# A change to a kernel

A Trainium2 kernel in raw Bass. Each change is traced through the code before it is run; then its result is given, and at the end why.

## The inputs

From the reference program:

~~~python
D_MODEL = 1024
BATCH = 1
SEQ = 512
DEPTH = 2
N_META = 16
GRID_W = 64
EPS = 1e-6
MLA_HEADS = D_MODEL // 128
MLA_NOPE = 64
MLA_ROPE = 32
MLA_V = 64
MLA_Q_RANK = D_MODEL // 4
MLA_KV_RANK = D_MODEL // 8
ROPE_THETA = 10000.0
Q_BLOCK = 128
NAT_HEADS = D_MODEL // 128
NAT_DIM = 64
WIN_ROWS = 8
WIN_COLS = 16
HY_WIDTH = D_MODEL // 2
HY_ORDER = 2
HY_SHORT = 3
HY_BANDS = 16
HY_EMB = 1 + 2 * HY_BANDS
HY_FFN = 64
HY_DIRS = 2
HY_TARGET = 1e-2
HY_MIN_RATE = math.log(1.0 / HY_TARGET) / 1.5
HY_MAX_RATE = math.log(1.0 / HY_TARGET) / 0.3
CF_WIDTH = D_MODEL // 2
CF_KERNEL = 31
MOE_GROUPS = 4
MOE_EXPERTS = 8
MOE_TOPK = 2
MOE_HIDDEN = D_MODEL // 4
A_IN_SIZES = (MLA_Q_RANK, MLA_KV_RANK, MLA_ROPE, NAT_HEADS * NAT_DIM, NAT_HEADS * NAT_DIM, NAT_HEADS * NAT_DIM)
A_OUT_WIDTH = MLA_HEADS * MLA_V + NAT_HEADS * NAT_DIM
C_IN_WIDTH = (HY_ORDER + 1) * HY_WIDTH + 2 * CF_WIDTH
C_OUT_WIDTH = HY_WIDTH + CF_WIDTH
~~~

The reference program's inputs, by name, type and shape:

~~~text
x: float32 [1, 512, 1024]
meta_tokens: float32 [16, 1024]
norm_mix: float32 [2, 1024]
norm_ffn: float32 [2, 1024]
norm_final: float32 [1024]
a_w_in: float32 [1, 1024, 1952]
mla_q_norm: float32 [1, 256]
mla_w_uq: float32 [1, 256, 768]
mla_kv_norm: float32 [1, 128]
mla_w_ukv: float32 [1, 128, 1024]
nat_rpb: float32 [1, 8, 15, 31]
a_w_out: float32 [1, 1024, 1024]
c_w_in: float32 [1, 1024, 2560]
hy_short_w: float32 [1, 3, 1536]
hy_short_b: float32 [1, 1536]
hy_ffn_w1: float32 [1, 33, 64]
hy_ffn_b1: float32 [1, 64]
hy_ffn_w2: float32 [1, 64, 64]
hy_ffn_b2: float32 [1, 64]
hy_ffn_w3: float32 [1, 64, 2048]
hy_sin_freq: float32 [1, 64]
hy_log_decay: float32 [1, 2, 2, 512]
hy_bias: float32 [1, 2, 512]
cf_dw_w: float32 [1, 31, 512]
cf_dw_b: float32 [1, 512]
cf_ln_g: float32 [1, 512]
cf_ln_b: float32 [1, 512]
c_w_out: float32 [1, 1024, 1024]
moe_w_group: float32 [2, 1024, 4]
moe_b_group: float32 [2, 4]
moe_w_router: float32 [2, 4, 1024, 8]
moe_b_router: float32 [2, 4, 8]
moe_w1: float32 [2, 4, 8, 1024, 256]
moe_w3: float32 [2, 4, 8, 1024, 256]
moe_w2: float32 [2, 4, 8, 256, 1024]
~~~

## The kernel

This version passes the check below. Parts that the changes do not touch are left out, as marked.

~~~python
import math
from contextlib import ExitStack
import numpy as np
import concourse.bass as bass
from concourse import mybir
F32 = mybir.dt.float32
I32 = mybir.dt.int32
ALU = mybir.AluOpType
ACT = mybir.ActivationFunctionType
AX = mybir.AxisListType
P = 128
D = 1024
KC = D // P
META = 16
SEQ = 512
T = META + SEQ
HT = T // 2
NT = 5
EPS = 1e-6
HEADS = 8
NOPE, ROPE, VD = 64, 32, 64
QK = NOPE + ROPE
QR, KVR = 256, 128
# ... lines 24 to 30 stand in the diff
HYC = HYW // P
CFK = 31
PAD31 = CFK // 2
HY_EMB, HY_FFN = 33, 64
NFFT = 2 * T
NF = T + 1
FC = 5
# ... lines 38 to 43 left out
def time_cols(t):
    return slice(META + P * t, META + P * t + P) if t < 4 else slice(0, META)
def tile_cols(t):
    return slice(P * t, P * t + rows_of(t))
class Chain:
    def __init__(self, sem):
        self.sem, self.n = sem, 0
    def link(self, eng, ins):
        self.n += 1
        ins.then_inc(self.sem, 1)
        eng.wait_ge(self.sem, self.n)
def build(nc, A):
    top = ExitStack()
    def sem(name):
        return top.enter_context(nc.semaphore(name))
    reused = {}
    def sem_again(name):
        if name not in reused:
            reused[name] = sem(name)
        return reused[name]
    def clear(*sems):
        for s in sems:
            nc.gpsimd.sem_clear(s)
    def scope_alloc(scope):
        def alloc(name, shape, dt=F32):
            return scope.enter_context(nc.sbuf_tensor(name, shape, dt))
        return alloc
    with top:
        sb = scope_alloc(top)
        ps = top.enter_context(nc.psum_tensor("ps", [P, 8, 512], F32))
        flat = ps[:, :, :].rearrange("p a b -> p (a b)")
        def pair(s, rows=slice(0, P)):
            return ps[rows, 2 * s:2 * s + 2, 0:HT]
        def halves(ap):
            return ap.rearrange("p (a b) -> p a b", a=2)
        h = sb("h", [P, NT, D])
        ident = sb("ident", [P, P])
        ones = sb("ones", [P, P])
# ... lines 82 to 110 stand in the diff
            s_tp, s_ea, s_ed = sem_again("norm_turned"), sem_again("norm_act_copied"), sem_again("norm_dve_copied")
            with ExitStack() as scope:
                al = scope_alloc(scope)
                gbc = al(f"{tag}_gbc", [P, D])
                ssq, ms, rt, rs = (al(f"{tag}_{n}", [P, NT]) for n in ("ssq", "ms", "rt", "rs"))
                with nc.Block() as block:
                    @block.sync
                    def _(sp):
                        sp.dma_start(gbc[:, :], gain).then_inc(s_gain, 16)
# ... lines 120 to 155 left out
                    def _(pe):
                        if yT is None:
                            return
                        for t in range(NT):
                            r = rows_of(t)
                            pe.wait_ge(s_xn, t + 1)
                            xc = xn[0:r, t, :].rearrange("p (q c) -> p c q", c=KC)
                            for half in range(2):
                                if t == 4:
                                    pe.wait_ge(s_ed if half else s_ea, 1)
                                bank = (2 * t + half) % 8
                                for c in range(4):
                                    last = pe.transpose(ps[:, bank, c * P:c * P + r], xc[:, 4 * half + c, :], ident[0:r, 0:r])
                                last.then_inc(s_tp, 1)
            clear(s_gain, s_set, s_sq, s_ms, s_rt, s_xn, s_tp, s_ea, s_ed)
# ... lines 171 to 183 stand in the diff
                        for k in range(KC):
                            last = pe.matmul(ps[0:rows_of(t), j % 8, :], chunk(k)[:, cols(t)], wo[:, k, n * 512:(n + 1) * 512],
                                             start=k == 0, stop=k == KC - 1)
# ... lines 187 to 220 stand in the diff
            lat, late, val = al(tag + "later", [P, P]), al(tag + "later_e", [NE, NE]), al(tag + "valid", [P, NT])
            f4, f8, erow, ecol, xrow = al(tag + "f4", [P, 4]), al(tag + "f8", [P, 8]), al(tag + "erow", [P, NE]), \
                al(tag + "ecol", [NE, 1]), al(tag + "xrow", [NE, NX])
# ... lines 224 to 233 left out
            s_ld, s_lg, s_ga, s_ex, s_M, s_cum, s_nt, s_base, s_ind, s_xe = sems(
# ... lines 235 to 239 left out
            with nc.Block() as block:
# ... lines 241 to 244 left out
                def _(sp):
                    for dst, name in loads:
                        sp.dma_start(dst, A[name]).then_inc(s_ld, 16)
# ... lines 248 to 270 left out
                def _(act):
                    act.wait_ge(s_ga, 1)
                    act.activation(g4[:, :, :], m4[:, :, :], ACT.Exp).then_inc(s_ex, 1)
                    act.wait_ge(s_ga, 2)
                    act.activation(col(EE), col(TMP), ACT.Exp).then_inc(s_ex, 1)
                @block.vector
                def _(dve):
# ... lines 278 to 336 left out
                    dve.tensor_scalar(ntb[:, :], ones[0:NE, :], nt[:, 0:1], None, ALU.mult).then_inc(s_nt, 1)
# ... lines 338 to 348 left out
                    for k, (rk, ex, b) in enumerate(((RK0, EX0, B0), (RK1, EX1, B1))):
                        tt(pr[:, :, :], OH[:, k, :, :], ps[:, 7, 0:NE].unsqueeze(1).to_broadcast([P, NT, NE]), ALU.mult)
                        reduce(col(b), pr[:, :, :], ALU.add)
                        ts(col(b), col(b), float(CAP), float((NE - 1) * CAP), ALU.mult, ALU.add)
                        ts(col(ex), col(ex), float(CAP), None, ALU.mult)
                        ts(col(LT), col(rk), float(CAP), None, ALU.is_lt)
                        tt(col(TMP), col(ex), col(b), ALU.subtract)
                        tt(col(TMP), col(TMP), col(LT), ALU.mult)
                        tt(col(TMP), col(TMP), col(b), ALU.add)
                        tt(col(TM2), col(TMP), col(rk), ALU.add)
                        do(dve.tensor_copy(posi[:, k, :], col(TM2)))
# ... lines 360 to 587 stand in the diff
                            dve.scalar_tensor_tensor(out=h[0:r, t, :], in0=yg[0:r, n, :], scalar=gate[0:r, k, t:t + 1],
# ... lines 589 to 598 stand in the diff
            Vn = al("Vn", [P, NT, HEADS * VD])
            with ExitStack() as scope:
                al = scope_alloc(scope)
                yT = al("yT_a", [P, KC, T])
                with ExitStack() as s2:
                    xn = scope_alloc(s2)("xn_a", [P, NT, D])
                    norm_phase("nrm0", A["norm_mix0"], xn, yT)
# ... lines 606 to 610 left out
                s_w = [sem(f"a1_w{j}_loaded") for j in range(R)]
                s_wnv, s_job, s_ea, s_ed = sem("a1_wnv_loaded"), sem("a1_product"), sem("a1_act_copied"), sem("a1_dve_copied")
                with ExitStack() as s2:
# ... lines 614 to 616 left out
                    with nc.Block() as block:
                        @block.sync
                        def _(sp):
                            for j in range(NJ):
                                if j >= R:
                                    sp.wait_ge(s_job, j - R + 1)
                                sp.dma_start(wr[:, j % R, :, :], A["wa"][j]).then_inc(s_w[j % R], 16)
                                if j == R - 1:
                                    sp.dma_start(wnv[:, :, :], A["wnv"]).then_inc(s_wnv, 16)
# ... lines 626 to 652 left out
                        def _(act):
                            for j in range(0, NJ + NT, 2):
                                copy_out(j, act, act.copy, s_ea)
                        @block.vector
                        def _(dve):
                            for j in range(1, NJ + NT, 2):
                                copy_out(j, dve, dve.tensor_copy, s_ed)
                with ExitStack() as s2:
# ... lines 661 to 677 left out
                    with nc.Block() as block:
                        @block.sync
                        def _(sp):
                            for dst, name in ((wuq[:, :, :], "wuq"), (wsw[:, :, :], "wsw"), (wkn[:, :], "wkn"), (wv[:, :], "wv"),
                                              (gl[:, :], "gl"), (rc[:, :], "rope_cos"), (rsn[:, :], "rope_sin")):
                                sp.dma_start(dst, A[name]).then_inc(s_ld, 16)
# ... lines 684 to 707 left out
                        def _(pool):
                            pool.wait_ge(s_kr, 1)
                            for g in range(HEADS):
                                pool.tensor_copy(kT[NOPE:QK, g, :], kr[NOPE:QK, :]).then_inc(s_kc, 1)
                            pool.wait_ge(s_kc, HEADS)
# ... lines 713 to 752 left out
                        def _(act):
                            act.wait_ge(s_ms, 2)
                            act.activation(sq[:, 0:2, :], mr[:, :, :], ACT.Sqrt).then_inc(s_rt, 1)
                            for g in range(HEADS):
                                act.wait_ge(s_q, g + 1)
                                act.copy(halves(qT[0:NOPE, g, :]), pair(2 * (g % 2), slice(0, NOPE))).then_inc(s_qa, 1)
                            for g in range(HEADS + NT):
                                act.wait_ge(s_k, g + 1)
                                if g < HEADS:
                                    act.copy(halves(kT[0:NOPE, g, :]), pair(g % 4, slice(0, NOPE))).then_inc(s_ka, 1)
# ... lines 763 to 770 stand in the diff
                al = scope_alloc(scope)
                Pb = al("Pb", [P, 2, NT, T])
                PT = al("PT", [P, 2, NT, T])
                tb = al("tb", [P, HEADS, 14, GRID_W])
                mk = al("mk", [P, GRID_W])
                mx, ng, sm, rc = (al(f"at_{n}", [P, 10]) for n in ("mx", "ng", "sm", "rc"))
                s_tb, s_bias, s_sc, s_ng, s_ex, s_rc, s_pn, s_tr, s_te, s_pv, s_me = (sem(f"at_{n}") for n in (
                    "table_loaded", "bias_ready", "scores", "max_ready", "exps", "reciprocal", "normed",
                    "turned", "turned_copied", "pv", "merged"))
                s_cl = sem("at_meta_cleared")
# ... lines 781 to 787 left out
                with nc.Block() as block:
                    @block.sync
                    def _(sp):
                        sp.dma_start(tb[:, :, :, :], A["nat_table"]).then_inc(s_tb, 16)
# ... lines 792 to 797 stand in the diff
                            if n < STEPS:
                                g, t = divmod(n, NT)
                                s, r = n % 2, rows_of(t)
                                if n >= 2:
                                    pe.wait_ge(s_ex, n - 1)
                                if g < HEADS:
                                    for k in range(2):
                                        last = pe.matmul(ps[0:r, 2 * s + k, 0:HT], qT[0:QK, g, time_cols(t)],
# ... lines 806 to 814 left out
                                last.then_inc(s_sc, 1)
# ... lines 816 to 841 left out
                    def _(dve):
# ... lines 843 to 847 left out
                        for n in range(STEPS + LAG):
                            if n < STEPS:
# ... lines 850 to 860 left out
                                else:
# ... lines 862 to 870 left out
                                    cols = T if t < 4 else META
# ... lines 872 to 890 left out
                    def _(act):
                        for n in range(STEPS + PVLAG + NT):
                            if n < STEPS:
# ... lines 894 to 898 left out
                                if g < HEADS:
                                    if t == 0 and g >= 2:
                                        act.wait_ge(s_tr, NT * (g - 1))
                                    act.activation(halves(prob(n)), pair(n % 2, slice(0, r)), ACT.Exp, bias=ng[0:r, b:b + 1],
                                                   scale=MLA_SCALE, accum_out=sm[0:r, b:b + 1]).then_inc(s_ex, 1)
                                else:
                                    row = prob(n)[:, 0:T if t < 4 else META]
                                    act.activation(row, row, ACT.Exp, bias=ng[0:r, b:b + 1],
                                                   accum_out=sm[0:r, b:b + 1]).then_inc(s_ex, 1)
                            m = n - LAG - NT
                            if m >= 0 and m % NT == 0 and m // NT < NH:
# ... lines 910 to 912 left out
                                act.copy(halves(mT[o:o + 64, g // 2, :]), pair(3, slice(o, o + 64))).then_inc(s_me, 1)
                    @block.gpsimd
                    def _(pool):
                        for n in range(STEPS):
                            g, t = divmod(n, NT)
                            b = n % 10
# ... lines 919 to 926 stand in the diff
            glu = al("glu", [P, HYC, T + 2 * PAD31])
            cc = al("cc", [P, HYC, T])
            with ExitStack() as scope:
                al = scope_alloc(scope)
                yT = al("yT_c", [P, KC, T])
                with ExitStack() as s2:
                    xn = scope_alloc(s2)("xn_c", [P, NT, D])
# ... lines 934 to 938 left out
                sg = al("c1_sigmoid", [P, 2, T])
                sw = al("short_w", [P, NHY, 3])
                sbias = al("short_b", [P, NHY])
                s_w = [sem(f"c1_w{j}_loaded") for j in range(R)]
                s_ld, s_pad, s_job, s_ea, s_ed, s_cv = (sem(f"c1_{n}") for n in (
                    "short_loaded", "pads_set", "product", "act_copied", "gated", "short_done"))
                with nc.Block() as block:
                    @block.sync
                    def _(sp):
                        sp.dma_start(sw[:, :, :], A["short_w"]).then_inc(s_ld, 16)
                        sp.dma_start(sbias[:, :], A["short_b"]).then_inc(s_ld, 16)
                        for j in range(NJ):
                            if j >= R:
                                sp.wait_ge(s_job, j - R + 1)
                            sp.dma_start(wr[:, j % R, :, :], A["wc"][j]).then_inc(s_w[j % R], 16)
# ... lines 954 to 1009 left out
            with ExitStack() as scope:
# ... lines 1011 to 1013 left out
                CD = al("CD", [P, 2 * FC, HYW])
# ... lines 1015 to 1020 left out
                w3 = al("w3f", [HY_FFN, 4, HYW])
                feat = al("feat", [HY_EMB, T])
                w1 = al("w1f", [HY_EMB, HY_FFN])
                w2 = al("w2f", [HY_FFN, HY_FFN])
# ... lines 1025 to 1034 left out
                s_tp, s_zt, s_sp, s_se, s_ab, s_cx, s_iv, s_z, s_dw = (sem(f"c2_{n}") for n in (
# ... lines 1036 to 1038 left out
                with nc.Block() as block:
# ... lines 1040 to 1044 left out
                    def _(sp):
                        for dst, name in small:
                            sp.dma_start(dst, A[name]).then_inc(s_ld, 16)
                        sp.dma_start(dft[:, :, :], A["dft"]).then_inc(s_ld2, 16)
                        sp.dma_start(idft[:, :, :], A["idft"]).then_inc(s_ld2, 16)
# ... lines 1050 to 1136 left out
                    def _(dve):
# ... lines 1138 to 1163 left out
                        for o in range(2):
# ... lines 1165 to 1181 left out
                            for m in range(FC):
                                bank = 2 * (m % 2)
# ... lines 1184 to 1189 left out
                                C, Dm = CD[:, m, :], CD[:, FC + m, :]
# ... lines 1191 to 1206 left out
            with ExitStack() as scope:
                al = scope_alloc(scope)
                wo = al("wo_c", [P, KC, D])
                s_wo = sem("c5_w_loaded")
                with ExitStack() as s2:
# ... lines 1212 to 1216 left out
                    with nc.Block() as block:
                        @block.sync
                        def _(sp):
                            sp.dma_start(lg[:, :, :], A["ln_gb"]).then_inc(s_ld, 16)
                            load_out_weights(sp, wo, A["c_w_out"], s_wo)
                        @block.tensor
                        def _(pe):
                            for n in range(2):
                                for c in range(HYC):
                                    last = pe.matmul(ps[:, n, 0:HT], ones[:, :], cc[:, c, n * HT:(n + 1) * HT], start=c == 0, stop=c == HYC - 1)
                            last.then_inc(s_s1, 1)
                            pe.wait_ge(s_sq, 1)
                            for n in range(2):
                                for c in range(HYC):
                                    last = pe.matmul(ps[:, 2 + n, 0:HT], ones[:, :], sq[:, c, n * HT:(n + 1) * HT], start=c == 0, stop=c == HYC - 1)
                            last.then_inc(s_s2, 1)
                        @block.vector
                        def _(dve):
# ... lines 1235 to 1238 left out
                            dve.tensor_tensor(sq[:, :, :], cc[:, :, :], cc[:, :, :], ALU.mult).then_inc(s_sq, 1)
# ... lines 1240 to 1243 left out
                            dve.tensor_tensor(cc[:, :, :], cc[:, :, :], bc, ALU.mult).then_inc(s_xc, 1)
                        @block.scalar
                        def _(act):
                            act.wait_ge(s_ms, 1)
                            act.activation(rt[:, :], mu[:, :], ACT.Sqrt).then_inc(s_rt, 1)
                            act.wait_ge(s_ld, 16)
                            act.wait_ge(s_xc, 1)
                            for c in range(HYC):
# ... lines 1252 to 1259 stand in the diff
            s_out = sem("output_stored")
            with nc.Block() as block:
                @block.sync
                def _(sp):
                    for t in range(4):
                        sp.dma_start(A["out"][0, P * t:P * t + P, :], xn[:, t, :]).then_inc(s_out, 16)
                    sp.wait_ge(s_out, 64)
# ... lines 1267 to 1272 stand in the diff
    c, s = np.cos(ang), np.sin(ang)
    t["rope_cos"] = np.tile(np.concatenate([c, c]), (4, 1))
    t["rope_sin"] = np.tile(np.concatenate([-s, s]), (4, 1))
# ... lines 1276 to 1310 left out
def lay_out(x):
    a = dict(tables())
    by_chunk = lambda w: w.reshape(P, KC, -1, P).transpose(2, 0, 1, 3)
    cols = lambda v: v.reshape(-1, P).T
# ... lines 1315 to 1334 left out
    half, qc = np.divmod(np.arange(P), GRID_W)
# ... lines 1336 to 1371 left out
~~~

## The check

Each version is built for the chip and then run in the instruction-level simulator with its race detector on. The run must end, and the outputs must be finite and agree with the reference within bounds. A version can fail by a data race, a semaphore race, a deadlock, NaN or inf, wrong values, a read of memory that it has not written, or a refusal by the build. The simulator fills memory that was never written with NaN and refuses most reads of bytes that still belong to an earlier tile.

## Change 1, to the kernel above

~~~diff
--- before.py
+++ after.py
@@ -24,7 +24,8 @@
 WIN_ROWS, WIN_COLS, GRID_W = 8, 16, 64
 GROUPS, EXPERTS, HID = 4, 8, 256
 NE = GROUPS * EXPERTS
-CAP = 96
+CAP = 64
+RING = 4
 NX = (2 * T - 1) // CAP
 SLOTS = (NE + NX) * CAP
 HYW = 512
@@ -82,29 +83,23 @@
         dve_chain, act_chain = Chain(sem("dve_chain")), Chain(sem("act_chain"))
         xs = nc.dram_tensor("xs_rows", [SLOTS, D], F32).ap()
         ys = nc.dram_tensor("ys_rows", [SLOTS, D], F32).ap()
-        s_in, s_one, s_zero, s_clear = sem("inputs_loaded"), sem("ones_set"), sem("zeros_set"), sem("slots_cleared")
-        with ExitStack() as scope:
-            zeros = scope_alloc(scope)("zeros", [CAP, D])
-            with nc.Block() as block:
-                @block.sync
-                def _(sp):
-                    sp.dma_start(h[:, 0:4, :], A["x"].rearrange("b (t p) d -> p (b t) d", p=P)).then_inc(s_in, 16)
-                    sp.dma_start(h[0:META, 4, :], A["meta_tokens"]).then_inc(s_in, 16)
-                    sp.dma_start(ident[:, :], A["ident"]).then_inc(s_in, 16)
-                    sp.wait_ge(s_in, 48)
-                @block.vector
-                def _(dve):
-                    dve.memset(zeros[:, :], 0.0).then_inc(s_zero, 1)
-                    dve.memset(ones[:, :], 1.0).then_inc(s_one, 1)
-                    dve.wait_ge(s_one, 1)
-                @block.scalar
-                def _(act):
-                    act.wait_ge(s_zero, 1)
-                    for n in range(SLOTS // CAP):
-                        act.dma_start(xs[n * CAP:(n + 1) * CAP, :], zeros[:, :]).then_inc(s_clear, 16)
-                    for n in range(NE, NE + NX):
-                        act.dma_start(ys[n * CAP:(n + 1) * CAP, :], zeros[:, :]).then_inc(s_clear, 16)
-                    act.wait_ge(s_clear, 16 * (NE + 2 * NX))
+        s_in, s_one, s_clear = sem("inputs_loaded"), sem("ones_set"), sem("slots_cleared")
+        with nc.Block() as block:
+            @block.sync
+            def _(sp):
+                sp.dma_start(h[:, 0:4, :], A["x"].rearrange("b (t p) d -> p (b t) d", p=P)).then_inc(s_in, 16)
+                sp.dma_start(h[0:META, 4, :], A["meta_tokens"]).then_inc(s_in, 16)
+                sp.dma_start(ident[:, :], A["ident"]).then_inc(s_in, 16)
+                sp.wait_ge(s_in, 48)
+            @block.vector
+            def _(dve):
+                dve.memset(ones[:, :], 1.0).then_inc(s_one, 1)
+                dve.wait_ge(s_one, 1)
+        def clear_slots(eng):
+            rows = [xs[n:n + P, :] for n in range(0, SLOTS, P)] + [ys[n:n + P, :] for n in range(NE * CAP, SLOTS, P)]
+            for r in rows:
+                eng.dma_start(r, A["zeros"]).then_inc(s_clear, 16)
+            eng.wait_ge(s_clear, 16 * len(rows))
         def norm_phase(tag, gain, xn, yT):
             s_gain, s_set, s_sq, s_ms, s_rt, s_xn = (sem_again(f"norm_{n}") for n in (
                 "gain_loaded", "ssq_set", "squares_summed", "mean_ready", "root_ready", "xn_ready"))
@@ -171,13 +166,16 @@
         def load_out_weights(sp, wo, w, s_wo):
             for k in range(KC):
                 sp.dma_start(wo[:, k, :], w[k * P:(k + 1) * P, :]).then_inc(s_wo, 16)
-        def out_phase(tag, chunk, wo, s_wo, cols):
+        def out_phase(tag, chunk, wo, s_wo, cols, tiles, prefetch):
             s_job, s_add = sem(f"{tag}_product"), sem(f"{tag}_added")
             with nc.Block() as block:
+                @block.sync
+                def _(sp):
+                    prefetch(sp)
                 @block.tensor
                 def _(pe):
                     pe.wait_ge(s_wo, 16 * KC)
-                    for j in range(2 * NT):
+                    for j in range(2 * tiles):
                         t, n = divmod(j, 2)
                         if j >= 8:
                             pe.wait_ge(s_add, j - 7)
@@ -187,34 +185,51 @@
                         last.then_inc(s_job, 1)
                 @block.vector
                 def _(dve):
-                    for j in range(2 * NT):
+                    for j in range(2 * tiles):
                         t, n = divmod(j, 2)
                         r = rows_of(t)
                         hh = h[0:r, t, n * 512:(n + 1) * 512]
                         dve.wait_ge(s_job, j + 1)
                         dve.tensor_tensor(hh, hh, ps[0:r, j % 8, :], ALU.add).then_inc(s_add, 1)
-                    dve.wait_ge(s_add, 2 * NT)
-        def moe_phase(L):
+                    dve.wait_ge(s_add, 2 * tiles)
+        def expert_weights(L, ring_scope):
             W = [A[n][L].rearrange("g e a b -> (g e) a b") for n in ("moe_w1", "moe_w3", "moe_w2")]
             W1, W3 = (w.rearrange("e (p c) f -> e p c f", c=KC) for w in W[0:2])
             W2 = W[2].rearrange("e (p c) n -> e p c n", c=2)
+            def ral(name, shape):
+                return ring_scope.enter_context(nc.sbuf_tensor(f"m{L}_{name}", shape, F32, side="right"))
+            w1, w3, w2 = ral("w1", [P, RING, KC, HID]), ral("w3", [P, RING, KC, HID]), ral("w2", [P, RING, 2, D])
+            s_w13 = [sem_again(f"moe_w13_{r}") for r in range(RING)]
+            s_w2 = [sem_again(f"moe_w2_{r}") for r in range(RING)]
+            def load_w13(sp, e, r, sm=None):
+                sp.dma_start(w1[:, r, :, :], W1[e]).then_inc(sm or s_w13[r], 16)
+                sp.dma_start(w3[:, r, :, :], W3[e]).then_inc(sm or s_w13[r], 16)
+            def load_w2(sp, e, r, sm=None):
+                sp.dma_start(w2[:, r, :, :], W2[e]).then_inc(sm or s_w2[r], 16)
+            def prefetch(sp):
+                for r in range(RING):
+                    load_w13(sp, r, r)
+                    load_w2(sp, r, r)
+            return w1, w3, w2, s_w13, s_w2, load_w13, load_w2, prefetch
+        def moe_phase(L, weights, ring_scope, tiles):
             tag = f"m{L}_"
             def sems(*names):
                 return [sem_again("moe_" + n) for n in names]
             with ExitStack() as moe:
                 al = scope_alloc(moe)
-                xn = al(tag + "xn", [P, NT, D])
                 gate = al(tag + "gate", [P, 2, NT])
                 posi = al(tag + "posi", [P, 2, NT], I32)
                 xe = al(tag + "extra", [1, NX + 1], I32)
                 with ExitStack() as scope:
                     al = scope_alloc(scope)
+                    xn = al(tag + "xn", [P, NT, D])
                     yT = al(tag + "yT", [P, KC, T])
                     norm_phase(f"nrm{2 * L + 1}", A[f"norm_ffn{L}"], xn, yT)
                     route_phase(L, tag, sems, al, yT, gate, posi, xe)
-                scatter_phase(tag, xn, posi)
-                expert_phase(tag, sems, W1, W3, W2, xe)
-                combine_phase(tag, sems, gate, posi)
+                    scatter_phase(tag, xn, posi, tiles)
+                expert_phase(tag, sems, weights, xe)
+                ring_scope.close()
+                combine_phase(tag, sems, gate, posi, tiles)
         def route_phase(L, tag, sems, al, yT, gate, posi, xe):
             NL = GROUPS + NE
             wr, br = al(tag + "wr", [P, KC, NL]), al(tag + "br", [P, NL])
@@ -360,228 +375,221 @@
                     dve.wait_ge(s_xe, 1)
                     do(dve.tensor_copy(xe[:, :], ps[0:1, 6, 0:NX + 1]))
             clear(s_ld, s_lg, s_ga, s_ex, s_M, s_cum, s_nt, s_base, s_ind, s_xe)
-        def scatter_phase(tag, xn, posi):
+        def scatter_phase(tag, xn, posi, tiles):
             s_sc = sem(tag + "rows_scattered")
             with nc.Block() as block:
                 @block.gpsimd
                 def _(pool):
-                    for t in range(NT):
+                    for t in range(tiles):
                         for k in range(2):
                             r = rows_of(t)
                             pool.indirect_dma_start(xs[:, :], bass.IndirectOffsetOnAxis(posi[0:r, k, t:t + 1], 0),
                                                     xn[0:r, t, :], None).then_inc(s_sc, 16)
-                    pool.wait_ge(s_sc, 2 * NT * 16)
-        def expert_phase(tag, sems, W1, W3, W2, xe):
+                    pool.wait_ge(s_sc, 2 * tiles * 16)
+        def expert_phase(tag, sems, weights, xe):
+            w1, w3, w2, s_w13, s_w2, load_w13, load_w2, _ = weights
             with ExitStack() as scope:
                 al = scope_alloc(scope)
-                w1, w3 = al(tag + "w1", [P, 2, KC, HID]), al(tag + "w3", [P, 2, KC, HID])
-                w2 = al(tag + "w2", [P, 2, 2, D])
-                xg = al(tag + "xg", [CAP, 2, D])
+                xg = al(tag + "xg", [CAP, RING, D])
                 xgT = al(tag + "xgT", [P, KC, CAP])
-                sg, hd = al(tag + "sg", [CAP, HID]), al(tag + "hd", [CAP, HID])
+                sg, hd = al(tag + "sg", [P, HID]), al(tag + "hd", [CAP, HID])
                 hT = al(tag + "hT", [P, 2, CAP])
-                yb = al(tag + "yb", [CAP, 2, D])
-                s_w13 = list(sems("w13_0", "w13_1"))
-                s_w2 = list(sems("w2_0", "w2_1"))
-                s_x = list(sems("x_0", "x_1"))
-                s_yo = list(sems("y_out_0", "y_out_1"))
-                s_tx, s_txc, s_ab, s_sg, s_hd, s_th, s_thc, s_y, s_ya, s_yd = sems(
+                yb = al(tag + "yb", [P, 2, D // 2])
+                s_x = sems(*(f"x_{r}" for r in range(RING)))
+                s_yo = sems("y_out_0", "y_out_1")
+                s_tx, s_txc, s_ab, s_sg, s_hd, s_th, s_thc, s_y, s_yd = sems(
                     "x_turned", "xT_copied", "hidden_products", "silu_done", "hidden_ready", "hidden_turned", "hT_copied",
-                    "y_product", "y_act_copied", "y_dve_copied")
+                    "y_product", "y_copied")
                 s_ew, s_ex, s_eo = sems("extra_weights", "extra_x", "extra_y_out")
-                C = slice(0, CAP)
-                def turn_x(pe, u):
-                    xc = xg[:, u, :].rearrange("p (q c) -> p c q", c=KC)
+                C, UP = slice(0, CAP), slice(CAP, 2 * CAP)
+                Q = NE // RING
+                def turn_x(pe, r, sm=None, value=None):
+                    pe.wait_ge(s_x[r], 16)
+                    if value is not None:
+                        pe.wait_ge(sm or s_x[r], value)
+                    xc = xg[:, r, :].rearrange("p (q c) -> p c q", c=KC)
                     for c in range(KC):
-                        last = pe.transpose(ps[:, c // 4, (c % 4) * CAP:(c % 4 + 1) * CAP], xc[:, c, :], ident[C, C])
+                        last = pe.transpose(ps[:, 0, c * CAP:(c + 1) * CAP], xc[:, c, :], ident[C, C])
                     last.then_inc(s_tx, 1)
-                def hidden(pe, w, bank, u):
+                def hidden(pe, r, bank):
                     for c in range(KC):
-                        last = pe.matmul(ps[C, bank, 0:HID], xgT[:, c, :], w[:, u, c, :], start=c == 0, stop=c == KC - 1)
-                    return last
-                def turn_hidden(pe):
+                        pe.matmul(ps[C, bank, 0:HID], xgT[:, c, :], w1[:, r, c, :], start=c == 0, stop=c == KC - 1)
+                        last = pe.matmul(ps[UP, bank, 0:HID], xgT[:, c, :], w3[:, r, c, :], start=c == 0, stop=c == KC - 1)
+                    last.then_inc(s_ab, 1)
+                def turn_hidden(pe, value):
+                    pe.wait_ge(s_hd, 1)
+                    pe.wait_ge(s_hd, value)
                     hc = hd[:, :].rearrange("p (q c) -> p c q", c=2)
                     for c in range(2):
-                        last = pe.transpose(ps[:, 4, c * CAP:(c + 1) * CAP], hc[:, c, :], ident[C, C])
+                        last = pe.transpose(ps[:, 1, c * CAP:(c + 1) * CAP], hc[:, c, :], ident[C, C])
                     last.then_inc(s_th, 1)
-                def output(pe, u):
-                    for n in range(2):
-                        for c in range(2):
-                            last = pe.matmul(ps[C, 5 + n, :], hT[:, c, :], w2[:, u, c, n * 512:(n + 1) * 512], start=c == 0, stop=c == 1)
+                def output(pe, r):
+                    for c in range(2):
+                        pe.matmul(ps[C, 5, :], hT[:, c, :], w2[:, r, c, 0:512], start=c == 0, stop=c == 1)
+                        last = pe.matmul(ps[UP, 5, :], hT[:, c, :], w2[:, r, c, 512:D], start=c == 0, stop=c == 1)
                     last.then_inc(s_y, 1)
-                def pe_step(pe, e, q, u, first=False, last=False):
+                def pe_step(pe, e, q, r, last=False):
                     pe.wait_ge(s_txc, e + 1)
-                    pe.wait_ge(s_w13[u], 32 * (q + 1))
-                    if not first:
-                        pe.wait_ge(s_hd, e)
-                    hidden(pe, w1, 2, u)
-                    if not first:
-                        turn_hidden(pe)
-                    hidden(pe, w3, 3, u).then_inc(s_ab, 1)
+                    pe.wait_ge(s_w13[r], 32 * (q + 1))
+                    hidden(pe, r, 2 + r % 2)
+                    turn_hidden(pe, e)
                     if not last:
-                        pe.wait_ge(s_x[1 - u], 16 * (q + 1 + u))
-                        turn_x(pe, 1 - u)
-                    if not first:
-                        pe_output(pe, e, q - 1 + u, 1 - u)
-                def pe_output(pe, e, q, u):
+                        n = (r + 1) % RING
+                        turn_x(pe, n, value=16 * (q + (2 if n == 0 else 1)))
+                    pe_output(pe, e, q if r else q - 1, (r - 1) % RING)
+                def pe_output(pe, e, q, r):
                     pe.wait_ge(s_thc, e)
-                    pe.wait_ge(s_w2[u], 16 * (q + 1))
-                    pe.wait_ge(s_ya, e)
+                    pe.wait_ge(s_w2[r], 16 * (q + 1))
                     pe.wait_ge(s_yd, e)
-                    output(pe, u)
+                    output(pe, r)
                 def copy_xT(act, e):
                     act.wait_ge(s_tx, e + 1)
-                    act.copy(xgT[:, :, :].rearrange("p (a c) n -> p a (c n)", a=2), ps[:, 0:2, 0:4 * CAP]).then_inc(s_txc, 1)
-                def silu(act, e):
+                    act.copy(xgT[:, :, :].rearrange("p c n -> p (c n)"), ps[:, 0, :]).then_inc(s_txc, 1)
+                def silu(act, e, bank):
                     act.wait_ge(s_ab, e + 1)
-                    act.activation(sg[:, :], ps[C, 2, 0:HID], ACT.Silu).then_inc(s_sg, 1)
-                def hide(dve, e):
+                    act.activation(sg[UP, :], ps[C, bank, 0:HID], ACT.Silu).then_inc(s_sg, 1)
+                def store_y(act, e, u, sm):
+                    act.wait_ge(s_yd, e + 2)
+                    for n, part in enumerate((C, UP)):
+                        act.dma_start(slot_rows(ys, e)[:, n * 512:(n + 1) * 512], yb[part, u, :]).then_inc(sm, 16)
+                def hide(dve, e, bank):
                     dve.wait_ge(s_sg, e + 1)
-                    dve.tensor_tensor(hd[:, :], sg[:, :], ps[C, 3, 0:HID], ALU.mult).then_inc(s_hd, 1)
+                    dve.tensor_tensor(hd[:, :], sg[UP, :], ps[UP, bank, 0:HID], ALU.mult).then_inc(s_hd, 1)
                 def copy_hT(dve, e):
                     dve.wait_ge(s_th, e + 1)
-                    dve.tensor_copy(hT[:, :, :].rearrange("p a b -> p (a b)"), ps[:, 4, 0:2 * CAP]).then_inc(s_thc, 1)
-                def load_w13(sp, e, u, sm):
-                    sp.dma_start(w1[:, u, :, :], W1[e]).then_inc(sm, 16)
-                    sp.dma_start(w3[:, u, :, :], W3[e]).then_inc(sm, 16)
-                def load_w2(sp, e, u, sm):
-                    sp.dma_start(w2[:, u, :, :], W2[e]).then_inc(sm, 16)
+                    dve.tensor_copy(hT[:, :, :].rearrange("p a b -> p (a b)"), ps[:, 1, 0:2 * CAP]).then_inc(s_thc, 1)
+                def copy_y(dve, e, u):
+                    dve.wait_ge(s_y, e + 1)
+                    dve.tensor_copy(yb[:, u, :], ps[:, 5, :]).then_inc(s_yd, 1)
                 def slot_rows(buf, e):
                     return buf[bass.ds(e * CAP, CAP), :]
                 with nc.Block() as block:
                     @block.sync
                     def _(sp):
-                        def load_x(e, u, sm):
-                            sp.dma_start(xg[:, u, :], slot_rows(xs, e)).then_inc(sm, 16)
-                        for e in range(2):
-                            load_x(e, e, s_x[e])
-                            load_w13(sp, e, e, s_w13[e])
-                            load_w2(sp, e, e, s_w2[e])
-                        with sp.Fori(0, NE // 2 - 1) as i:
-                            for u in range(2):
-                                sp.wait_ge(s_tx, 2 * i + u + 1)
-                                load_x(2 * i + 2 + u, u, s_x[u])
-                                sp.wait_ge(s_ab, 2 * i + u + 1)
-                                load_w13(sp, 2 * i + 2 + u, u, s_w13[u])
-                                sp.wait_ge(s_y, 2 * i + u + 1)
-                                load_w2(sp, 2 * i + 2 + u, u, s_w2[u])
+                        def load_x(e, r, sm):
+                            sp.dma_start(xg[:, r, :], slot_rows(xs, e)).then_inc(sm, 16)
+                        for r in range(RING):
+                            load_x(r, r, s_x[r])
+                        with sp.Fori(0, Q - 1) as i:
+                            for r in range(RING):
+                                e = RING * i + RING + r
+                                sp.wait_ge(s_tx, RING * i + r + 1)
+                                load_x(e, r, s_x[r])
+                                sp.wait_ge(s_ab, RING * i + r + 1)
+                                load_w13(sp, e, r)
+                                sp.wait_ge(s_y, RING * i + r + 1)
+                                load_w2(sp, e, r)
                         n_extra = sp.value_load(xe[0:1, 0:1], min_val=0, max_val=NX)
                         with sp.If(n_extra > 0):
-                            with sp.Fori(0, n_extra) as j:
-                                sp.wait_ge(s_y, NE + j)
-                                load_x(NE + j, 0, s_ex)
-                                e = sp.value_load(xe[0:1, bass.ds(j + 1, 1)], min_val=0, max_val=NE - 1)
-                                load_w13(sp, e, 0, s_ew)
-                                load_w2(sp, e, 0, s_ew)
+                            sp.wait_ge(s_y, NE - RING + 1)
+                            e = sp.value_load(xe[0:1, 1:2], min_val=0, max_val=NE - 1)
+                            load_x(NE, 0, s_ex)
+                            load_w13(sp, e, 0, s_ew)
+                            load_w2(sp, e, 0, s_ew)
+                            with sp.If(n_extra > 1):
+                                with sp.Fori(1, n_extra) as j:
+                                    sp.wait_ge(s_y, NE + j)
+                                    e = sp.value_load(xe[0:1, bass.ds(j + 1, 1)], min_val=0, max_val=NE - 1)
+                                    load_x(NE + j, 0, s_ex)
+                                    load_w13(sp, e, 0, s_ew)
+                                    load_w2(sp, e, 0, s_ew)
+                            with sp.Else():
+                                sp.nop()
                     @block.tensor
                     def _(pe):
-                        pe.wait_ge(s_x[0], 16)
                         turn_x(pe, 0)
-                        pe_step(pe, 0, 0, 0, first=True)
-                        with pe.Fori(0, NE // 2 - 1) as i:
-                            pe_step(pe, 2 * i + 1, i, 1)
-                            pe_step(pe, 2 * i + 2, i + 1, 0)
-                        pe_step(pe, NE - 1, NE // 2 - 1, 1, last=True)
-                        pe.wait_ge(s_hd, NE)
-                        turn_hidden(pe)
-                        pe_output(pe, NE, NE // 2 - 1, 1)
+                        pe.wait_ge(s_txc, 1)
+                        pe.wait_ge(s_w13[0], 32)
+                        hidden(pe, 0, 2)
+                        turn_x(pe, 1)
+                        with pe.Fori(0, Q - 1) as i:
+                            for k in range(RING):
+                                r = (k + 1) % RING
+                                pe_step(pe, RING * i + k + 1, i + (k + 1) // RING, r)
+                        for e in range(NE - RING + 1, NE):
+                            pe_step(pe, e, Q - 1, e % RING, last=e == NE - 1)
+                        turn_hidden(pe, NE)
+                        pe_output(pe, NE, Q - 1, RING - 1)
                         n_extra = pe.value_load(xe[0:1, 0:1], min_val=0, max_val=NX)
                         with pe.If(n_extra > 0):
                             with pe.Fori(0, n_extra) as j:
+                                turn_x(pe, 0, s_ex, 16 * (j + 1))
+                                pe.wait_ge(s_txc, NE + j + 1)
                                 pe.wait_ge(s_ew, 48 * (j + 1))
-                                pe.wait_ge(s_ex, 16 * (j + 1))
-                                turn_x(pe, 0)
-                                pe.wait_ge(s_txc, NE + j + 1)
-                                hidden(pe, w1, 2, 0)
-                                hidden(pe, w3, 3, 0).then_inc(s_ab, 1)
-                                pe.wait_ge(s_hd, NE + j + 1)
-                                turn_hidden(pe)
+                                hidden(pe, 0, 2)
+                                turn_hidden(pe, NE + j + 1)
                                 pe.wait_ge(s_thc, NE + j + 1)
-                                pe.wait_ge(s_ya, NE + j + 1)
                                 pe.wait_ge(s_yd, NE + j + 1)
                                 output(pe, 0)
-                    def copy_y(eng, copy, e, u, half, done):
-                        eng.wait_ge(s_y, e + 1)
-                        copy(yb[:, u, half * 512:(half + 1) * 512], ps[C, 5 + half, :]).then_inc(done, 1)
                     @block.scalar
                     def _(act):
-                        act.sem_inc(s_ya, 1)
-                        copy_xT(act, 0)
-                        def act_step(e, q, u, first=False, last=False):
-                            silu(act, e)
+                        def act_step(e, r, last=False):
+                            act.wait_ge(s_hd, e)
+                            silu(act, e, 2 + r % 2)
                             if not last:
                                 copy_xT(act, e + 1)
-                            if not first:
-                                copy_prev(e, q - 1 + u, 1 - u)
-                        def store_y(e, u, sm):
-                            act.wait_ge(s_ya, e + 2)
-                            act.wait_ge(s_yd, e + 2)
-                            act.dma_start(slot_rows(ys, e), yb[:, u, :]).then_inc(sm, 16)
-                        def copy_prev(e, q, u, waits=True):
-                            if waits:
-                                act.wait_ge(s_yo[u], 16 * q)
-                            copy_y(act, act.copy, e - 1, u, 0, s_ya)
-                            store_y(e - 1, u, s_yo[u])
-                        act_step(0, 0, 0, first=True)
-                        silu(act, 1); copy_xT(act, 2); copy_prev(1, 0, 0, False)
-                        silu(act, 2); copy_xT(act, 3); copy_prev(2, 0, 1, False)
-                        with act.Fori(1, NE // 2 - 1) as i:
-                            act_step(2 * i + 1, i, 1)
-                            act_step(2 * i + 2, i + 1, 0)
-                        act_step(NE - 1, NE // 2 - 1, 1, last=True)
-                        copy_prev(NE, NE // 2 - 1, 1)
+                            store_y(act, e - 1, (r - 1) % 2, s_yo[(r - 1) % 2])
+                        copy_xT(act, 0)
+                        silu(act, 0, 2)
+                        copy_xT(act, 1)
+                        with act.Fori(0, Q - 1) as i:
+                            for k in range(RING):
+                                act_step(RING * i + k + 1, (k + 1) % RING)
+                        for e in range(NE - RING + 1, NE):
+                            act_step(e, e % RING, last=e == NE - 1)
+                        store_y(act, NE - 1, 1, s_yo[1])
                         for u in range(2):
-                            act.wait_ge(s_yo[u], 16 * (NE // 2))
+                            act.wait_ge(s_yo[u], 16 + 32 * (NE // 2))
                         n_extra = act.value_load(xe[0:1, 0:1], min_val=0, max_val=NX)
                         with act.If(n_extra > 0):
                             with act.Fori(0, n_extra) as j:
                                 copy_xT(act, NE + j)
-                                silu(act, NE + j)
-                                copy_y(act, act.copy, NE + j, 0, 0, s_ya)
-                                store_y(NE + j, 0, s_eo)
-                                act.wait_ge(s_eo, 16 * (j + 1))
+                                act.wait_ge(s_hd, NE + j)
+                                silu(act, NE + j, 2)
+                                store_y(act, NE + j, 0, s_eo)
+                                act.wait_ge(s_eo, 32 * (j + 1))
                     @block.vector
                     def _(dve):
                         dve.sem_inc(s_yd, 1)
-                        def dve_step(e, q, u, waits=True):
+                        for u in range(2):
+                            dve.sem_inc(s_yo[u], 16)
+                        hide(dve, 0, 2)
+                        with dve.Fori(0, Q - 1) as i:
+                            for k in range(RING):
+                                e = RING * i + k + 1
+                                hide(dve, e, 2 + (k + 1) % 2)
+                                copy_hT(dve, e - 1)
+                                dve.wait_ge(s_yo[k % 2], 16 + 32 * (RING // 2 * i + k // 2))
+                                copy_y(dve, e - 1, k % 2)
+                        for e in range(NE - RING + 1, NE + 1):
+                            if e < NE:
+                                hide(dve, e, 2 + e % 2)
                             copy_hT(dve, e - 1)
-                            hide(dve, e)
-                            if waits:
-                                dve.wait_ge(s_yo[1 - u], 16 * (q - 1 + u))
-                            copy_y(dve, dve.tensor_copy, e - 1, 1 - u, 1, s_yd)
-                        hide(dve, 0)
-                        dve_step(1, 0, 1, False)
-                        dve_step(2, 1, 0, False)
-                        with dve.Fori(1, NE // 2 - 1) as i:
-                            dve_step(2 * i + 1, i, 1)
-                            dve_step(2 * i + 2, i + 1, 0)
-                        dve_step(NE - 1, NE // 2 - 1, 1)
-                        copy_hT(dve, NE - 1)
-                        dve.wait_ge(s_yo[1], 16 * (NE // 2 - 1))
-                        copy_y(dve, dve.tensor_copy, NE - 1, 1, 1, s_yd)
+                            dve.wait_ge(s_yo[(e - 1) % 2], 16 + 32 * ((e - 1) // 2))
+                            copy_y(dve, e - 1, (e - 1) % 2)
                         n_extra = dve.value_load(xe[0:1, 0:1], min_val=0, max_val=NX)
                         with dve.If(n_extra > 0):
                             with dve.Fori(0, n_extra) as j:
-                                hide(dve, NE + j)
+                                hide(dve, NE + j, 2)
                                 copy_hT(dve, NE + j)
-                                copy_y(dve, dve.tensor_copy, NE + j, 0, 1, s_yd)
-            clear(*s_w13, *s_w2, *s_x, *s_yo, s_tx, s_txc, s_ab, s_sg, s_hd, s_th, s_thc, s_y, s_ya, s_yd, s_ew, s_ex, s_eo)
-        def combine_phase(tag, sems, gate, posi):
+                                copy_y(dve, NE + j, 0)
+            clear(*s_w13, *s_w2, *s_x, *s_yo, s_tx, s_txc, s_ab, s_sg, s_hd, s_th, s_thc, s_y, s_yd, s_ew, s_ex, s_eo)
+        def combine_phase(tag, sems, gate, posi, tiles):
             with ExitStack() as scope:
-                yg = scope_alloc(scope)(tag + "yg", [P, 2 * NT, D])
+                yg = scope_alloc(scope)(tag + "yg", [P, 2 * tiles, D])
                 s_add, = sems("rows_added")
-                s_g = [sem(f"{tag}gather{n}") for n in range(2 * NT)]
+                s_g = [sem(f"{tag}gather{n}") for n in range(2 * tiles)]
                 with nc.Block() as block:
                     @block.gpsimd
                     def _(pool):
-                        for n in range(2 * NT):
+                        for n in range(2 * tiles):
                             t, k = divmod(n, 2)
                             r = rows_of(t)
                             pool.indirect_dma_start(yg[0:r, n, :], None, ys[:, :],
                                                     bass.IndirectOffsetOnAxis(posi[0:r, k, t:t + 1], 0)).then_inc(s_g[n], 16)
                     @block.vector
                     def _(dve):
-                        for n in range(2 * NT):
+                        for n in range(2 * tiles):
                             t, k = divmod(n, 2)
                             r = rows_of(t)
                             dve.wait_ge(s_g[n], 16)
@@ -589,10 +597,13 @@
                                                      in1=h[0:r, t, :], op0=ALU.mult, op1=ALU.add).then_inc(s_add, 1)
                             dve.wait_ge(s_add, n + 1)
             clear(s_add)
-        with ExitStack() as attn:
-            al = scope_alloc(attn)
+        with ExitStack() as last:
+          al = scope_alloc(last)
+          mT = al("mT", [P, KC, T])
+          with ExitStack() as attn:
             qkT = al("qkT", [P, 2 * HEADS, T])
             qT, kT = qkT[:, 0:HEADS, :], qkT[:, HEADS:2 * HEADS, :]
+            al = scope_alloc(attn)
             Vm = al("Vm", [P, NT, HEADS * VD])
             nqT = al("nqT", [P, 4, T])
             nkT = al("nkT", [P, 4, T])
@@ -763,8 +774,6 @@
                                 else:
                                     t = g - HEADS
                                     act.copy(Vm[0:rows_of(t), t, :], ps[0:rows_of(t), 2 * (g % 4), :]).then_inc(s_ka, 1)
-            al = scope_alloc(attn)
-            mT = al("mT", [P, KC, T])
             wo = qkT[:, :, :].rearrange("p a b -> p (a b)")[:, 0:KC * D].rearrange("p (k n) -> p k n", k=KC)
             s_wo = sem("a4_w_loaded")
             with ExitStack() as scope:
@@ -792,6 +801,7 @@
                         sp.dma_start(mk[:, :], A["nat_mask"]).then_inc(s_tb, 16)
                         sp.wait_ge(s_sc, HEADS * NT)
                         load_out_weights(sp, wo, A["a_w_out"], s_wo)
+                        clear_slots(sp)
                     @block.tensor
                     def _(pe):
                         for n in range(STEPS + PVLAG + NT):
@@ -919,8 +929,10 @@
                             row = prob(n)[:, 0:T if g < HEADS or t < 4 else META]
                             pool.wait_ge(s_rc, n + 1)
                             pool.tensor_scalar(row, row, rc[0:rows_of(t), b:b + 1], None, ALU.mult).then_inc(s_pn, 1)
-            out_phase("a4", lambda k: mT[:, k, :], wo, s_wo, tile_cols)
-        moe_phase(0)
+          ring = ExitStack()
+          weights = expert_weights(0, ring)
+          out_phase("a4", lambda k: mT[:, k, :], wo, s_wo, tile_cols, NT, weights[-1])
+        moe_phase(0, weights, ring, NT)
         with ExitStack() as conv:
             al = scope_alloc(conv)
             hy = al("hy", [P, 3 * HYC, T])
@@ -1252,8 +1264,10 @@
                                 act.activation(cc[:, c, :], cc[:, c, :], ACT.Silu, bias=lg[:, 1, c:c + 1],
                                                scale=lg[:, 0, c:c + 1]).then_inc(s_out, 1)
                             act.wait_ge(s_out, HYC)
-                out_phase("c5", lambda k: hy[:, k, :] if k < HYC else cc[:, k - HYC, :], wo, s_wo, time_cols)
-        moe_phase(1)
+                ring = ExitStack()
+                weights = expert_weights(1, ring)
+                out_phase("c5", lambda k: hy[:, k, :] if k < HYC else cc[:, k - HYC, :], wo, s_wo, time_cols, NT - 1, weights[-1])
+        moe_phase(1, weights, ring, NT - 1)
         with ExitStack() as scope:
             xn = scope_alloc(scope)("xn_out", [P, NT, D])
             norm_phase("nrm4", A["norm_final"], xn, None)
@@ -1267,6 +1281,7 @@
 def tables():
     t = {}
     t["ident"] = np.eye(P, dtype=np.float32)
+    t["zeros"] = np.zeros((P, D))
     pos = np.arange(T, dtype=np.float32)
     inv = (np.float32(10000.0) ** (-np.arange(0, ROPE, 2, dtype=np.float32) / ROPE)).astype(np.float32)
     ang = (inv[:, None] * pos[None, :]).astype(np.float32)
~~~

### Trace

1. Hunks in order.
- Constants: CAP 96→64, RING=4. NX=1055//64=16, SLOTS=48*64=3072.
- Setup: `zeros` tile removed. `clear_slots` copies `A["zeros"]` into `xs`/`ys` on `s_clear`.
- `out_phase`: `tiles`, and a sync stream calling `prefetch`.
- `expert_weights`: right-side `w1`, `w3`, `w2`, and `s_w13`/`s_w2` per ring slot.
- `moe_phase`: `xn` moves into the inner scope, the ring closes before combine.
- `scatter_phase`/`combine_phase`: `tiles`.
- `expert_phase`: rings of four for `xg`, packed halves in banks 2/3 and 5, transposes in banks 0 and 1, `sg` on 128 partitions, `s_ya` dropped, `s_yo` preset to 16, new step orders on every engine.
- Attention: `mT` and `qkT` belong to `last`. c5 runs four tiles. `zeros` table added.

2. Do the slot clears cover everything? xs: 3072/128 = 24 copies. ys from 2048: 8 copies. The wait is 16*32=512, a full count. They run in the attention block, before layer 0's scatter, on the sync queue, and the wait holds the stream there. Extra blocks are at most 1055//64 = 16, equal to NX. `np.zeros((P, D))` is float64 where it is made; whether `lay_out` casts it stands in left-out lines, so it is not guessed.

3. Do views outlive their storage? At `qkT = al(...)`, `al` is still `scope_alloc(last)`; the attn rebinding comes after it. So `wo`, a view of `qkT`, survives through the a4 `out_phase`, and `mT` too. Closed.

4. Space with the ring: `w1` 4*8*256*4=32768 bytes, the same for `w3`, and `w2` 4*2*1024*4=32768, in total 98304. At c5: h, ident and ones 21504; hy 25344; glu 8928; cc 8448; wo_c 32768; ring 98304: 195296, against about 212992. About 17 KiB is left. At a4: 21504+16896+33792+98304=170496. Both fit as printed.

5. Layer 1 leaves out tile 4. `h[:,4]` is stale but finite, it is still normed and routed, and its slots hold layer 0 rows or zeros. Output stores read t=0..3 only. Nothing needed is lost.

6. Ring semaphores. Prefetch gives `s_w13[r]`=32 and `s_w2[r]`=16. `pe_step` for e=1: r=1, q=0, waits 32. For e=4: k=3, q=1, r=0, waits 64; the reload for e=4 waits `s_ab`≥1, so hidden(0) has read slot 0. For e=31: q=7, waits 256. `turn_x` for e=4 comes from r=3, n=0, q=0: value 32, right. Each slot has one reload in flight, since the next one waits for PE to have consumed it. Layer 1 prefetch follows the layer 0 `clear`. Closed by these counts.

7. New operands. `ps[UP, bank, 0:HID]` starts at partition 64, column tile 64, and its bits belong to quadrants 2 and 3; the Trainium skill's PSUM page makes groups in different quadrants of a bank independent, so the interleaved `start` flags do not clear each other. Transposes: 8*64 fp32 = 2048 bytes, exactly bank 0. `hide` reads `sg[UP, :]` in SBUF and one PSUM input, both at partition 64. `silu` moves 0..63 to 64..127, a 64-partition span at start 64.

8. `xgT`: `copy_xT(1)` waits `s_tx`≥2, from `turn_x(1)`, which follows hidden(0) in PE order. Matmuls complete in order, so hidden(0) has finished reading. Bank 0: `turn_x(1)` follows `s_txc`≥1. Middle trip, e=10: `s_txc`≥11, hidden(10), then turn_x(11). Holds.

9. Banks 2/3: hidden(e+2) returns to the bank of e. PE passed `s_hd`≥e+1 in `turn_hidden` of step e+1, so hide(e) is done. Bank 1: `pe_output` waits `s_thc`≥e before the next turn. Bank 5: `s_yd`≥e with the preset of one means the copy of e-2 is done. `hT`: `copy_hT(e-1)` needs `s_th`≥e, after output(e-2) on PE. `sg`: `act.wait_ge(s_hd, e)` comes before silu(e). All ordered.

10. What protects `hd`, which is single, `[CAP, HID]`? Readers: `turn_hidden(pe, e)` transposes the `hd` that hide(e-1) wrote. Writer: hide(e).
PE in `pe_step(e)`: `hidden(pe, r, 2 + r % 2)`, whose last matmul does `then_inc(s_ab, 1)`, then `turn_hidden(pe, e)`.
Scalar: `s_hd`≥e, `s_ab`≥e+1, then silu(e) raises `s_sg` to e+1.
Vector: `hide(dve, e, ...)` waits only `s_sg`≥e+1, writes `hd`, and only afterwards `copy_hT(dve, e - 1)` waits `s_th`≥e.

11. By hand, e=1. Hide(0) makes `s_hd`=1. PE finishes hidden(1), `s_ab`=2. Scalar sees `s_hd`≥1 and `s_ab`≥2, silu(1), `s_sg`=2. Vector passes `s_sg`≥2 and writes `hd[:, :]`. PE meanwhile starts the two transposes of `hd` behind hidden(1); their completion raises `s_th` to 1, which nobody has waited for before that write.

12. Can another wait order it? The removed version put `turn_hidden(pe)` before the w3 product carrying `s_ab`, and `copy_hT` before `hide` in `dve_step`; either ordered the pair. Both orders are gone. `s_hd`≥e on PE bounds the read from below only. PE order covers instructions before the increment of `s_ab`, not after it. The vector wait on `s_yo` and the `s_y` wait for e-2 concern earlier outputs. Nothing closes it. It recurs at e=10 (hide(10) against the turn of 9) and e=31; only the turn of 31 is safe, as no hide precedes `copy_hT(31)`.

13. Output buffers. `s_yo[u]` starts at 16; the copy of e=2 into yb[0] waits 48, both half stores of e=0; e=30 waits 16+32*15=496; scalar's last wait is 528, all 16 pairs. The Trainium skill's DMA page asks that a DMA semaphore be 0 at its first DMA use, and this preset breaks that rule; the printed counts still match, so the consequence is only a risk.

14. Extra blocks: slot 0 was last used by e=28, and the sync wait `s_y`≥29 covers it. Later ones wait `s_y`≥NE+j. `hd` there is safe, since hide(NE+j) follows `copy_hT` of the previous one. No cycle shows: hidden(e) depends on earlier stages only.

15. Weighing: the `hd` write-after-read pair is unordered at every step from e=1 to 31, in both layers, whatever the routing. Timing may favour the transposes, leaving values right, but a race detector should report it at e=1 of layer 0. The preset of `s_yo` and the float64 table are lesser doubts. The forecast is a data race on `hd` between the tensor engine's transpose and the vector engine's product.

Verdict before the run: it fails with a data race (chance of passing: 10 in 100).

### Result

The version failed with a data race.

~~~text
RaceCondition: Single-core race (core 0)
WRITE(m0_hd) without proper synchronization with prior op READ(m0_hd) which is PE instruction #1324, but this WRITE is only synchronized with PE instructions through #1323.
Prior Instruction I-4129 :  PE Matmult wait:S[moe_hidden_ready]>=R[PE_tmp_4126] out=[dt.float32@ps_set+512:[[4096, 128], [1, 64]]] in=[dt.float32@ident_set:[[128, 64], [1, 64]], dt.float32@m0_hd_set:[[256, 64], [2, 128]]] start_tensor_calc=True stop_tensor_calc=True is_transpose=True tile_size=(64, 128) tile_position=(0, 0) 
Current Instruction I-4657 : DVE TensorTensor wait:S[moe_silu_done]>=R[DVE_tmp_4654] out=[dt.float32@m0_hd_set:[[256, 64], [1, 256]]] in=[dt.float32@m0_sg_set+16384:[[256, 64], [1, 256]], dt.float32@ps_set+263680:[[4096, 64], [1, 256]]] op=AluOpType.mult  update:S[moe_hidden_ready]++1
~~~

## Trying a fix

Steps 10 to 12 found this: the READ of `m0_hd` is a transpose of `turn_hidden`, PE #1324. The WRITE is the product of `hide`, I-4657, waiting only on `moe_silu_done`, which covers PE through #1323. Taking `copy_hT(dve, e - 1)` first supplies the missing `s_th` wait.

~~~diff
--- before.py
+++ after.py
@@ -558,12 +558,12 @@
                             for k in range(RING):
                                 e = RING * i + k + 1
+                                copy_hT(dve, e - 1)
                                 hide(dve, e, 2 + (k + 1) % 2)
-                                copy_hT(dve, e - 1)
                                 dve.wait_ge(s_yo[k % 2], 16 + 32 * (RING // 2 * i + k // 2))
                                 copy_y(dve, e - 1, k % 2)
                         for e in range(NE - RING + 1, NE + 1):
+                            copy_hT(dve, e - 1)
                             if e < NE:
                                 hide(dve, e, 2 + e % 2)
-                            copy_hT(dve, e - 1)
                             dve.wait_ge(s_yo[(e - 1) % 2], 16 + 32 * ((e - 1) // 2))
                             copy_y(dve, e - 1, (e - 1) % 2)
~~~

Before `hide` writes block e, `copy_hT` now waits for `s_th` to reach e, so both transposes of block e-1 have read `hd`. No cycle arises: `turn_hidden(pe, e)` needs only `hidden` of e and `hide` of e-1. Counts and space stay unchanged, and extra blocks already have this order. The remaining doubts are faults that the early stop hid, such as the preset `s_yo` or the extra-block loops. Chance of passing: 80 in 100.

The patched version passed the check.

The run confirms that the reordered version passes the whole check; it was not run on a chip. The patch cures the fault in both vector loops, though no run tested the reordering of either loop alone. It gives up the overlap of the product of e with the turn of e-1, which the single `hd` does not allow. A wait for `s_th`>=e inside `hide` would be another place, and would leave that copy behind the product.

## Why change 1 failed

The deciding rule is from the code and the message: an increment on one PE instruction says nothing of a later one.

A chip is exposed too: the Trainium skill's overview says engines synchronize only through semaphores and calls unsynchronized access to the same memory a real hazard. Whether timing would spare the data is not run.

The trace in hindsight. The forecast before the first run was right. Steps 10 to 12 decided it, and they hold. The message confirms the pair: step 15 expects "at e=1 of layer 0", and the PSUM offset 263680 = 64*4096 + 1536 is bank 3 at partition 64, which fits e=1. Step 2 left the dtype of `zeros` to unprinted code; the patched version leaves that table as it was and passes, so it does not fail this check. The `s_yo` preset of step 13 also stands in the patched version. The simulator accepts it, while the DMA page asks for 0 at first DMA use; its effect on a chip is not run.

To carry over. When a change moves the increment that releases a later stage ahead of a read of a single-buffered tile, or swaps two waits on the writer's engine, check that the overwriting instruction is ordered, directly or through a chain of waits, after the completion of the last read. On the tensor engine, whose matmuls and transposes complete in order, the increment may sit on that read or on a later one of them.
